# A change to a kernel

A Trainium2 kernel in raw Bass for eight cores. Each change is traced through the code before it is run; then its result is given, and at the end why.

## The inputs

From the reference program:

~~~python
D_MODEL = 1024
BATCH = 8
SEQ = 4096
DEPTH = 1
DEC_BATCH = 32
DEC_SEQ = 64
CHUNK = 64
D_MIX = 2 * D_MODEL
D_A = D_MIX // 2
GMLP_HEADS = 8
GMLP_HEAD_DIM = D_A // GMLP_HEADS
GMLP_CHUNK = 128
D_B = D_MIX - D_A
SSM_HEAD_DIM = 64
SSM_HEADS = D_B // SSM_HEAD_DIM
SSM_GROUPS = 2
SSM_STATE = 128
GN = SSM_GROUPS * SSM_STATE
CONV_W = 4
CONV_DIM = D_B + 2 * GN
SSD_CHUNK = CHUNK
D_IN_PROJ = 3 * D_A + D_B + CONV_DIM + SSM_HEADS
SPLITS = (D_A, 2 * D_A, 3 * D_A, 3 * D_A + D_B, 3 * D_A + D_B + CONV_DIM)
EPS = 1e-5
def setup_inputs(seed: int = 0) -> dict:
    key = jax.random.key(seed)
    ks = jax.random.split(key, 20)
    nrm = jax.random.normal
    dt0 = jnp.exp(jax.random.uniform(ks[12], (DEPTH, SSM_HEADS)) * (np.log(0.1) - np.log(0.001)) + np.log(0.001))
    return {
        "x_prompt": nrm(ks[0], (BATCH, SEQ, D_MODEL), jnp.float32),
        "x_sample": nrm(ks[1], (DEC_BATCH, DEC_SEQ, D_MODEL), jnp.float32),
        "state_ssm": 0.1 * nrm(ks[2], (DEPTH, DEC_BATCH, SSM_HEADS, SSM_HEAD_DIM, SSM_STATE), jnp.float32),
        "state_conv": nrm(ks[3], (DEPTH, DEC_BATCH, CONV_W - 1, CONV_DIM), jnp.float32),
        "norm_in_w": 1.0 + 0.02 * nrm(ks[4], (DEPTH, D_MODEL), jnp.float32),
        "w_in": nrm(ks[5], (DEPTH, D_MODEL, D_IN_PROJ), jnp.float32) * D_MODEL ** -0.5,
        "gmlp_ln_w": 1.0 + 0.02 * nrm(ks[6], (DEPTH, D_A), jnp.float32),
        "gmlp_ln_b": 0.02 * nrm(ks[7], (DEPTH, D_A), jnp.float32),
        "gmlp_ws": nrm(ks[8], (DEPTH, GMLP_HEADS, GMLP_CHUNK, GMLP_CHUNK), jnp.float32) * GMLP_CHUNK ** -0.5,
        "gmlp_bs": 1.0 + 0.02 * nrm(ks[9], (DEPTH, GMLP_HEADS, GMLP_CHUNK), jnp.float32),
        "conv_w": nrm(ks[10], (DEPTH, CONV_W, CONV_DIM), jnp.float32) * CONV_W ** -0.5,
        "conv_b": 0.02 * nrm(ks[11], (DEPTH, CONV_DIM), jnp.float32),
        "dt_bias": dt0 + jnp.log(-jnp.expm1(-dt0)),
        "a_log": jnp.log(jax.random.uniform(ks[13], (DEPTH, SSM_HEADS), minval=1.0, maxval=16.0)),
        "d_skip": 1.0 + 0.02 * nrm(ks[14], (DEPTH, SSM_HEADS), jnp.float32),
        "ssm_norm_w": 1.0 + 0.02 * nrm(ks[15], (DEPTH, D_B), jnp.float32),
        "w_out": nrm(ks[16], (DEPTH, D_MIX, D_MODEL), jnp.float32) * D_MIX ** -0.5,
        "norm_f_w": 1.0 + 0.02 * nrm(ks[17], (D_MODEL,), jnp.float32),
    }
~~~

## The kernel

This version passes the check below. Parts that the changes do not touch are left out, as marked.

~~~python
import contextlib
import numpy as np
import concourse.bass as bass
import concourse.mybir as mybir
from concourse.bass_utils import run_bass_kernel_spmd
F32 = mybir.dt.float32
BF16 = mybir.dt.bfloat16
AF = mybir.ActivationFunctionType
ALU = mybir.AluOpType
AX = mybir.AxisListType
D = 1024
SEQ = 4096
NS = 4
# ... lines 14 to 27 left out
    def inc(self, ins):
        ins.then_inc(self.h, self.step)
        self.n += self.step
        return self.n
# ... lines 32 to 34 left out
        self.seen = {}
    def wait_ge(self, sem, v):
        if v > self.seen.get(sem, 0):
            self.eng.wait_ge(sem.h, v)
            self.seen[sem] = v
def v3(ap, inner):
    return ap.rearrange("p (a b) -> p a b", b=inner)
# ... lines 42 to 45 left out
def build_nc():
# ... lines 47 to 53 left out
    sssm = din("sssm", (NS, 1024, 128))
# ... lines 55 to 71 left out
    ossm_p = dout("ossm_p", (1024, 128))
    oconv_p = dout("oconv_p", (3, CONV))
    ossm_s = dout("ossm_s", (NS, 1024, 128))
# ... lines 75 to 80 left out
    rd = nc.dram_tensor("rd", [NTILES, 2, RDW], BF16).ap()
# ... lines 82 to 87 left out
    with es:
        def sb(name, shape, dt, scope=None):
            return (scope or es).enter_context(nc.sbuf_tensor(name, list(shape), dt))
        def sem(name, step=1):
            return Sem(nc, es, name, step)
        Wz = sb("Wz", (128, 8, D), BF16)
        Wv = sb("Wv", (128, 8, D + 16), BF16)
        xT = [sb("xT%d" % i, (128, 8, 512), BF16) for i in range(2)]
        identF = sb("identF", (128, 128), F32)
        identB = sb("identB", (128, 128), BF16)
# ... lines 98 to 105 left out
        cdp = sb("cdp", (128, 32, 16), F32)
        cds = sb("cds", (128, 4, 16), F32)
# ... lines 108 to 134 left out
        R0, R1, R2, MO = ps("R0"), ps("R1"), ps("R2"), ps("MO")
# ... lines 136 to 201 left out
        st_ov = sem("st_ov", 16)
        st_cv = sem("st_cv", 16)
# ... lines 204 to 218 left out
        dec_ready = sem("dec_ready")
# ... lines 220 to 248 left out
        z_full = sem("z_full")
        yo_full = sem("yo_full")
        st_full = sem("st_full")
        pe, act, dve, pool, sp = Eng(nc.tensor), Eng(nc.scalar), Eng(nc.vector), Eng(nc.gpsimd), Eng(nc.sync)
        Wvf = Wv[:].rearrange("p k n -> p (k n)")
        xbc = [Wvf[:, 0:3072].rearrange("p (c t) -> p c t", t=256), None]
        xtok = [Wvf[:, 3072:5632].rearrange("p (r c) -> p r c", c=1280), None]
# ... lines 256 to 292 left out
        def sp_hT(m):
# ... lines 294 to 299 left out
            T = ntok(m)
# ... lines 301 to 433 left out
        def dve_setup():
# ... lines 435 to 454 left out
            for h in range(8):
                step(nc.vector.scalar_tensor_tensor(out=Cc[:, h, :], in0=MO[:, h * 128:(h + 1) * 128], scalar=lnb_pp[:, h:h + 1],
                                                    in1=bsB[:, h * 128:(h + 1) * 128], op0=ALU.mult, op1=ALU.add))
# ... lines 458 to 460 left out
            step(nc.vector.tensor_copy(out=v3(sel[:], 64), in_=RmF[0:32, :].unsqueeze(2).to_broadcast([32, 16, 64])))
# ... lines 462 to 465 left out
            step(nc.vector.tensor_scalar(out=a_bc, in0=a_bc, scalar1=-1.0, scalar2=None, op0=ALU.mult))
            for j in range(8):
                step(nc.vector.tensor_scalar(out=diagD[:, j, :], in0=identF[:], scalar1=dsk_pp[:, j:j + 1], scalar2=None, op0=ALU.mult))
# ... lines 469 to 485 left out
        def pe_project():
            for m in range(NB):
                n, T = ntil(m), ntok(m)
                X = xT[m % 2]
# ... lines 490 to 493 left out
                def block(k, W, c, wsem, full):
# ... lines 495 to 499 left out
                    full.inc(ins)
# ... lines 501 to 527 left out
                for h in range(8):
# ... lines 529 to 537 left out
                    elif h == 1:
# ... lines 539 to 547 left out
            for q, (tl, w) in enumerate(((tailp, 3), (tails, 12))):
                for c in range(12):
# ... lines 550 to 553 left out
                    ins = nc.tensor.matmul(ring[kk][0:w, (c % 4) * 128:(c % 4 + 1) * 128], lhsT=tl[:, c, :], rhs=identF[:],
# ... lines 555 to 570 left out
        def pe_agT(m):
            pe.wait_ge(AG_ready, m + 1)
            for i in range(ntil(m)):
                ins = nc.tensor.matmul(MO[0:64, 512 + i * 128:512 + (i + 1) * 128], lhsT=AG4[:, i, :], rhs=identF[:],
# ... lines 575 to 581 left out
        def act_dec(m):
            n = ntil(m)
            act.wait_ge(warg_ready, m + 1)
            nc.scalar.activation(out=wdec[:, 4 * m:4 * m + n, :], in_=v3(warg[:, 0:16 * n], 16), func=AF.Exp)
            if m < 8:
                dec_ready.inc(nc.scalar.activation(out=cdp[:, 4 * m:4 * m + 4, :], in_=v3(tot[:], 16), func=AF.Exp))
            else:
                dec_ready.inc(nc.scalar.activation(out=cds[:], in_=v3(totq[:], 16), func=AF.Exp))
        def act_project():
# ... lines 591 to 593 left out
            for m in range(NB):
# ... lines 595 to 599 left out
                for i in range(n):
                    t = 4 * m + i
                    b = t % 2
                    R = (R0, R1, R2)[i % 3]
# ... lines 604 to 617 left out
                def conv_in(c):
                    k = 2 * n + (3 * c if c < 8 else 16 + c)
                    P = ring[k % 6][:, 0:T]
# ... lines 621 to 623 left out
                    nc.scalar.activation(out=acc[:, c % 3, 0:T], in_=P, func=AF.Identity, scale=cwb[:, c, 3:4], bias=cwb[:, c, 4:5])
                    act.wait_ge(carry_done, m + 1)
                    if m == 7:
                        nc.scalar.copy(out=tailp[:, c, :], in_=P[:, 509:512])
                    if m == 8:
                        nc.scalar.copy(out=tails[:, c, :].rearrange("p (b k) -> p b k", k=3), in_=v3(P, 64)[:, :, 61:64])
                        xraw_ready.inc(nc.scalar.copy(out=raws[:, c, :, 3:67], in_=v3(P, 64)))
                    else:
                        xraw_ready.inc(nc.scalar.copy(out=raw[:, c, 3:515], in_=P))
# ... lines 633 to 657 left out
        def dve_decay(m):
# ... lines 659 to 662 left out
            dve.wait_ge(dec_ready, m)
            nc.vector.tensor_copy(out=acu[:, 0:w], in_=MO[:, 512:512 + w])
            if m == 8:
                q4 = totq[:].rearrange("p (a b h) -> p a b h", b=2, h=16)
                nc.vector.tensor_copy(out=q4[:, :, 0, :], in_=v3(MO[:, 640:672], 16))
                nc.vector.tensor_copy(out=q4[:, :, 1, :], in_=v3(MO[:, 128:160], 16))
            dve.wait_ge(dve_own, dve_own.inc(nc.vector.tensor_copy(out=tot[:, 0:w], in_=MO[:, 576:576 + w])))
            dve.wait_ge(agT_full, m)
            nc.vector.tensor_copy(out=AG4[:, 0:n, 0:32].rearrange("p a (r h) -> p a r h", h=16),
                                  in_=v3(acu[:, 0:w], 16).unsqueeze(2).to_broadcast([128, n, 2, 16]))
            dve.wait_ge(lnd_ready, m + 1)
            dve.wait_ge(dve_own, dve_own.inc(nc.vector.tensor_tensor(out=Gt[:, 0:w], in0=lnd[:, 0:w], in1=acu[:, 0:w], op=ALU.subtract)))
            AG_ready.inc(nc.vector.tensor_copy(out=AG4[:, 0:n, 32:64].rearrange("p a (r h) -> p a r h", h=16),
                                               in_=v3(Gt[:, 0:w], 16).unsqueeze(2).to_broadcast([128, n, 2, 16])))
            warg_ready.inc(nc.vector.tensor_tensor(out=warg[:, 0:w], in0=Gt[:, 0:w], in1=tot[:, 0:w], op=ALU.add))
        def dve_split(m):
            T = ntok(m)
            P = MO[0:64, 512:512 + T]
            dve.wait_ge(agT_full, m + 1)
            dve.wait_ge(dve_own, dve_own.inc(nc.vector.tensor_copy(out=Vhi[:, 0:T], in_=P)))
            dve.wait_ge(dve_own, dve_own.inc(nc.vector.tensor_tensor(out=Vlo[:, 0:T], in0=P, in1=Vhi[:, 0:T], op=ALU.subtract)))
            dve.wait_ge(dve_own, dve_own.inc(nc.vector.tensor_scalar(out=Vlo[:, 0:T], in0=Vlo[:, 0:T], scalar1=ml, scalar2=None, op0=ALU.mult)))
            dve.wait_ge(st_ag, ST_AG * m)
            ag_ready.inc(nc.vector.scalar_tensor_tensor(out=Vag[:, 0:T], in0=Vhi[:, 0:T], scalar=mh, in1=Vlo[:, 0:T], op0=ALU.mult, op1=ALU.add))
        def dve_project():
            dve.wait_ge(pe_pro, 4)
            for m in range(NB):
                n, T = ntil(m), ntok(m)
                for i in range(n):
                    t = 4 * m + i
                    b = t % 2
                    R = (R0, R1, R2)[i % 3]
# ... lines 695 to 704 left out
                    nb_ready.inc(nc.vector.scalar_tensor_tensor(out=nb[b], in0=mv[b][:, 0:1], scalar=-1.0, in1=rv[b], op0=ALU.mult, op1=ALU.mult))
# ... lines 706 to 710 left out
                dve.wait_ge(dve_own, dve_own.inc(nc.vector.tensor_tensor(out=v3(dtr[:, 0:w], 16), in0=v3(MO[:, 0:w], 16),
                                                                        in1=dtb_bc.unsqueeze(1).to_broadcast([128, n, 16]), op=ALU.add)))
                dtr_ready.inc(nc.vector.scalar_tensor_tensor(out=sp1[:, 0:w], in0=dtr[:, 0:w], scalar=-1.0, in1=dtr[:, 0:w],
                                                             op0=ALU.mult, op1=ALU.min))
                def conv(c):
# ... lines 716 to 718 left out
                    else:
                        A = v3(acc[:, c % 3, 0:T], 64)
                    for k in range(3):
                        src = raw[:, c, k:k + T] if m < 8 else raws[:, c, :, k:k + 64]
                        ins = nc.vector.scalar_tensor_tensor(out=A, in0=src, scalar=cwb[:, c, k:k + 1], in1=A, op0=ALU.mult, op1=ALU.add)
# ... lines 724 to 726 left out
                for h in range(8):
# ... lines 728 to 733 left out
                    if h == 1:
                        dve.wait_ge(sp_ready, m + 1)
                        dve.wait_ge(lnd_ready, m)
                        dve.wait_ge(dve_own, dve_own.inc(nc.vector.scalar_tensor_tensor(out=dtv[:, 0:w], in0=dtr[:, 0:w], scalar=0.0,
                                                                                       in1=sp1[:, 0:w], op0=ALU.max, op1=ALU.add)))
                        nc.vector.tensor_scalar(out=dtc[:, 0:w], in0=dtv[:, 0:w], scalar1=1e-37, scalar2=None, op0=ALU.max)
                        dve.wait_ge(actot_full, m)
                        dA_ready.inc(nc.vector.tensor_tensor(out=v3(dA[:, 0:w], 16), in0=v3(dtv[:, 0:w], 16),
                                                             in1=a_bc.unsqueeze(1).to_broadcast([128, n, 16]), op=ALU.mult))
                    if h == 3 and m < 8:
                        dve.wait_ge(ld_stg, 16 * (m + 1))
                        dve.wait_ge(st_stb, 16 * m)
                        stb_ready.inc(nc.vector.tensor_scalar(out=stb[:], in0=stg[:], scalar1=snw_pp[:, m:m + 1], scalar2=None, op0=ALU.mult))
# ... lines 747 to 749 left out
                    ug_ready.inc(nc.vector.tensor_tensor(out=ug[h % 2][:, 0:T], in0=ring[(k + 2) % 6][:, 0:T], in1=sg[h % 2][:, 0:T], op=ALU.mult))
                    dve.wait_ge(mix_full, 8 * m + h + 1)
                    Pm = MO[:, (h % 2) * 512:(h % 2) * 512 + T]
                    if m < 8:
                        o3, p3, c3 = v3(mx[:, h % 2, 0:T], 128), v3(Pm, 128), Cc[:, h, :].unsqueeze(1).to_broadcast([128, 4, 128])
                    else:
                        o3, p3, c3 = v3(mx[:, h % 2, 0:T], 64), v3(Pm, 64), Cc[:, h, 0:64].unsqueeze(1).to_broadcast([128, 4, 64])
                    mx_ready.inc(nc.vector.scalar_tensor_tensor(out=o3, in0=p3, scalar=lnw_pp[:, h:h + 1], in1=c3, op0=ALU.mult, op1=ALU.add))
                for c in range(8, 12):
                    conv(c)
            for q, (dst, w) in enumerate(((acc[:, :, :].rearrange("p a b -> p (a b)"), 3), (XF[:, 2:4, :].rearrange("p a b -> p (a b)"), 12))):
# ... lines 761 to 763 left out
                for kk in range(3):
                    ins = nc.vector.tensor_copy(out=dst[0:w, kk * 512:(kk + 1) * 512], in_=ring[3 * q + kk][0:w, :])
                cvo_ready.inc(ins)
        def pool_project():
# ... lines 768 to 772 left out
            for m in range(NB):
# ... lines 774 to 780 left out
                if m == 8:
                    for i in range(2):
                        pool.wait_ge(ovx_ready, i + 1)
                        pool.wait_ge(ld_ln, 32)
                        pool.wait_ge(pool_own, pool_own.inc(nc.gpsimd.tensor_tensor(out=XF[:, i, :], in0=XF[:, i, :], in1=XF[:, 2, :], op=ALU.mult)))
                        ov_ready.inc(nc.gpsimd.tensor_tensor(out=XF[:, i, :], in0=XF[:, i, :], in1=XF[:, 3, :], op=ALU.add))
                for h in range(8):
# ... lines 788 to 793 left out
                    aT_ready.inc(nc.gpsimd.tensor_tensor(out=aTr[h % 4][:, 0:T], in0=mx[:, h % 2, 0:T], in1=ug[h % 2][:, 0:T], op=ALU.mult))
        def sp_ag(m):
# ... lines 796 to 799 left out
            for s in range(2):
                dst = rd[4 * m:4 * m + n, s, :].rearrange("t (r c) -> r t c", c=2176)[:, :, 0:128]
                st_ag.inc(nc.sync.dma_start(out=dst, in_=v3(Vag[16 * s:16 * s + 16, 0:T], 128)))
        ST_AG = 48
        def sp_xT(m):
            T = ntok(m)
# ... lines 806 to 808 left out
            else:
                sp.wait_ge(x_full, 108)
                sp.wait_ge(z_full, max(0, 8 * (m - 1)))
            ld_xT[(m + 1) % 2].inc(nc.sync.dma_start_transpose(out=xT[(m + 1) % 2][:, :, 0:T], in_=hd[512 * m:512 * m + T, :]))
        def sp_dec(f):
# ... lines 814 to 816 left out
            elif f > 1:
# ... lines 818 to 820 left out
            tk = slice(512 * m + c0, 512 * m + c0 + 256)
            ld_dec[s].inc(nc.sync.dma_start(out=LG[s][32:64, :], in_=agd[32:64, tk]))
            ld_dec[s].inc(nc.sync.dma_start(out=VA[s], in_=agd[0:32, tk]))
        def sp_half(f):
# ... lines 825 to 829 left out
            elif f > 1:
                sp.wait_ge(yo_full, 2 * (2 * f - 2))
            ld_xbc[s].inc(nc.sync.dma_start(out=xbc[s], in_=actd[m, :, :, c0:c0 + 256].rearrange("c p t -> p c t")))
            if f > 1:
                sp.wait_ge(st_full, 2 * (2 * f - 2))
            ld_xtok[s].inc(nc.sync.dma_start_transpose(out=xtok[s], in_=actd[m, 0:10, :, c0:c0 + 256].rearrange("c p t -> (c p) t")))
# ... lines 836 to 844 left out
        def sp_project():
            sp.wait_ge(pool_pro, POOL_PRO)
            for m in range(NB):
# ... lines 848 to 858 left out
                st_zero.inc(nc.sync.dma_start(out=rd[4 * m:4 * m + n].rearrange("t s (r c) -> (t s r c)", c=2176).rearrange("(p a f) -> p a f", p=128, f=544),
                                              in_=zer[:].unsqueeze(1).to_broadcast([128, n, 544])))
# ... lines 861 to 865 left out
                if m == 8:
                    for i in range(2):
                        sp.wait_ge(ov_ready, i + 1)
                        st_ov.inc(nc.sync.dma_start(out=ov_s[i * 128:(i + 1) * 128, :], in_=XF[:, i, :]))
# ... lines 870 to 891 left out
            st_cv.inc(nc.sync.dma_start(out=oconv_p, in_=acc[0:3, :, :].rearrange("p a b -> p (a b)")))
            sp.wait_ge(cvo_ready, 2)
            st_cv.inc(nc.sync.dma_start(out=oconv_s, in_=XF[0:12, 2:4, :].rearrange("p a b -> p (a b)")[:, 0:CONV]))
# ... lines 895 to 900 left out
        xhat = sb("xhat", (128, 4, D), BF16, esA)
# ... lines 902 to 909 left out
        stg = sb("stg", (128, D), F32, esA)
        stb = sb("stb", (128, D), BF16, esA)
# ... lines 912 to 917 left out
        Wo = sb("Wo", (128, 16, D), BF16)
        xbc[1] = sb("xbc1", (128, 12, 256), BF16)[:]
        xtok[1] = sb("xtok1", (128, 2, 1280), BF16)[:]
# ... lines 921 to 925 left out
        Et = [sb("Et%d" % i, (128, D), F32) for i in range(2)]
# ... lines 927 to 939 stand in the diff
        junkB = sb("junkB", (128, D), BF16)
# ... lines 941 to 948 left out
        ld_aT = [sem("ld_aT%d" % i, 16) for i in range(2)]
# ... lines 950 to 956 stand in the diff
        CB_full = sem("CB_full")
# ... lines 958 to 975 left out
        hdec_ready = sem("hdec_ready")
# ... lines 977 to 983 stand in the diff
            for s, v in ((x_full, 108), (mix_full, 72), (tailT_full, 2), (actot_full, 9), (act_ready, 108), (mx_ready, 72), (cvo_ready, 2),
                         (aT_ready, 72), (st_h[0], 16 * 17), (st_h[1], 16 * 17), (st_zero, 144), (st_stb, 128), (st_cv, 32), (st_ov, 32)):
                e.wait_ge(s, v)
            for s in st_act:
# ... lines 988 to 1000 stand in the diff
            O = [MO[:, 0:512], MO[:, 512:1024]]
            read_P = [(cvo_ready, 1), (cvo_ready, 1)]
# ... lines 1003 to 1005 left out
            def z_block(m, zb):
                T, b, X = ntok(m), zb % 2, xT[(m + 1) % 2]
                pe.wait_ge(ld_wz, 128)
                pe.wait_ge(ld_xT[(m + 1) % 2], 16 * (m // 2 + 5))
                pe.wait_ge(*read_P[b])
                for k in range(8):
                    ins = nc.tensor.matmul(P[b][:, 0:T], lhsT=Wz[:, k, zb * 128:(zb + 1) * 128], rhs=X[:, k, 0:T], start=(k == 0), stop=(k == 7))
                z_full.inc(ins)
                read_P[b] = (silz_ready, 8 * m + zb + 1)
            def cb(t, b):
# ... lines 1016 to 1018 left out
                tk = slice(128 * r, 128 * r + 128)
                for g in range(2):
                    ins = nc.tensor.matmul(Q[b][:, g * 128:(g + 1) * 128], lhsT=xbc[f % 2][:, 8 + g, tk], rhs=xbc[f % 2][:, 10 + g, tk],
# ... lines 1022 to 1033 left out
            def expo(t):
                f, r = t // 2, t % 2
                pe.wait_ge(ld_dec[f % 2], 32 * (f // 2 + 1))
                for b in range(2):
                    pe.wait_ge(*read_P[b])
                    for q in range(4):
                        k = 4 * b + q
                        ins = nc.tensor.matmul(P[b][:, q * 128:(q + 1) * 128], lhsT=sel[:, k * 128:(k + 1) * 128],
                                               rhs=VA[f % 2][:, 128 * r:128 * r + 128], start=True, stop=True)
                    E_full.inc(ins)
                    read_P[b] = (E_ready, 2 * t + b + 1)
            def inner(t, g):
                f, r = t // 2, t % 2
                tk = slice(128 * r, 128 * r + 128)
                pe.wait_ge(*read_Y[0])
                for q in range(4):
                    k = 4 * g + q
                    nc.tensor.matmul(R2[:, q * 128:(q + 1) * 128], lhsT=diagD[:, k, :], rhs=xbc[f % 2][:, k, tk], start=(q == 0), stop=False,
# ... lines 1052 to 1054 left out
                for q in range(8):
                    hd_ = 8 * g + q
                    p0 = 64 * (q % 2)
                    ins = nc.tensor.matmul(R2[p0:p0 + 64, (q // 2) * 128:(q // 2 + 1) * 128], lhsT=xtok[f % 2][:, r, hd_ * 64:(hd_ + 1) * 64],
                                           rhs=Mt[t % 2][:, hd_ * 128:(hd_ + 1) * 128], start=False, stop=(q == 7), skip_group_check=True)
# ... lines 1060 to 1083 stand in the diff
                for k in range(8):
                    ins = nc.tensor.matmul(Q[b][:, 0:128], lhsT=bT[t % 2][:, k, :], rhs=bT[t % 2][:, k, :], start=(k == 0), stop=(k == 7))
# ... lines 1086 to 1097 left out
            def out_b(t, c):
                pe.wait_ge(*read_O[c])
                for k in range(8):
# ... lines 1101 to 1119 stand in the diff
            for g in range(4):
                decay(0, g, (g + 1) % 2)
            expo(0)
            for t in range(35):
# ... lines 1124 to 1142 left out
                if t + 1 < 34:
                    expo(t + 1)
# ... lines 1145 to 1167 stand in the diff
                act.wait_ge(z_full, 8 * m + zb + 1)
                act.wait_ge(b_ready, max(0, 8 * (m - 1)))
                silz_ready.inc(nc.scalar.activation(out=silz[m % 2][:, zb, 0:T], in_=R0[:, (zb % 2) * 512:(zb % 2) * 512 + T], func=AF.Silu))
# ... lines 1171 to 1175 left out
            def eexp(t):
                for b in range(2):
                    act.wait_ge(E_full, 2 * t + b + 1)
# ... lines 1179 to 1190 stand in the diff
                act.wait_ge(xb_ready, max(0, 2 * (t - 1)))
                act.wait_ge(act_own, act_own.inc(nc.scalar.activation(out=dst, in_=src, func=AF.Ln, scale=1.0 / 1024, bias=epsc)))
                ready.inc(nc.scalar.activation(out=dst, in_=dst, func=AF.Exp, scale=-0.5))
            def final(t):
                act.wait_ge(xb_ready, 2 * t + 2)
                act.wait_ge(sq3_done, t)
                sq3_done.inc(nc.scalar.activation(out=junkB[:], in_=XR[t % 3][:], func=AF.Square, accum_out=sg3[t % 2]))
                act.wait_ge(sq3_done, t + 1)
# ... lines 1199 to 1210 stand in the diff
            act_lnd(8)
            for g in range(4):
                lexp(0, g)
# ... lines 1214 to 1219 stand in the diff
                        lexp(t + 1, g)
                if t >= 32:
# ... lines 1222 to 1226 left out
                    eexp(t + 1)
                if 1 <= t < 35:
# ... lines 1229 to 1246 stand in the diff
                k = 2 * t + g
                dve.wait_ge(yo_full, k + 1)
                dve.wait_ge(E_ready, k + 1)
                yoe_ready.inc(nc.vector.tensor_tensor(out=ye[g][:], in0=R2[:, 512:1024], in1=Et[t % 2][:, g * 512:(g + 1) * 512], op=ALU.mult))
                dve.wait_ge(yoe_ready, k + 1)
                dve.wait_ge(yd_full, k + 1)
                ydd_ready.inc(nc.vector.tensor_tensor(out=R2[:, 0:512], in0=R2[:, 0:512], in1=ye[g][:], op=ALU.add))
# ... lines 1254 to 1256 left out
                b_ready.inc(nc.vector.tensor_tensor(out=bT[t % 2][:, 4 * g:4 * g + 4, :], in0=v3(R2[:, 0:512], 128),
                                                    in1=silz[m % 2][:, 4 * g:4 * g + 4, 128 * p:128 * p + 128], op=ALU.mult))
            def cb_mask(t):
                tri = triF if t < 32 else triS
                dve.wait_ge(CB_full, t + 1)
                CBm_ready.inc(nc.vector.tensor_tensor(out=CBm[t % 2][:], in0=v3(R1[:, 0:256], 128),
                                                      in1=tri[:].unsqueeze(1).to_broadcast([128, 2, 128]), op=ALU.mult))
            def m_half(t, g):
                M3 = v3(Mt[t % 2][:, g * 1024:(g + 1) * 1024], 128)
                dve.wait_ge(CBm_ready, t + 1)
                dve.wait_ge(L_ready, 4 * t + 2 * g + 2)
                M_ready.inc(nc.vector.scalar_tensor_tensor(out=M3, in0=M3, scalar=3.0e38, in1=CBm[t % 2][:, g:g + 1, :].to_broadcast([128, 8, 128]),
                                                           op0=ALU.min, op1=ALU.mult))
            def add_a(t, c):
# ... lines 1271 to 1273 left out
                xa_ready.inc(nc.vector.tensor_tensor(out=X, in0=MO[:, c * 512:(c + 1) * 512], in1=X, op=ALU.add))
            def add_b(t, c):
# ... lines 1276 to 1279 left out
                xb_ready.inc(nc.vector.scalar_tensor_tensor(out=X, in0=MO[:, c * 512:(c + 1) * 512], scalar=rs2[t % 2], in1=X,
                                                            op0=ALU.mult, op1=ALU.add))
            def diag(t):
                dve.wait_ge(gram_full, t + 1)
                dve.wait_ge(rs2_ready, max(0, t - 1))
                dve.wait_ge(diag_ready, t)
# ... lines 1286 to 1301 stand in the diff
                dve.wait_ge(pairs_set, 4)
                nc.vector.tensor_copy(out=LG[b][64:128, :], in_=pairs[64:128, :])
# ... lines 1304 to 1310 stand in the diff
            dve_decay(8)
            for t in range(35):
# ... lines 1313 to 1324 left out
                if t + 1 < 34:
                    m_half(t + 1, 1)
# ... lines 1327 to 1361 stand in the diff
            step(nc.gpsimd.memset(pairs[:], 1.0))
            step(nc.gpsimd.affine_select(out=v3(pairs[:], 128), in_=v3(pairs[:], 128), pattern=[[0, 2], [1, 128]], compare_op=ALU.is_ge,
                                         fill=0.0, base=128, channel_multiplier=-2))
            pairs_set.inc(nc.gpsimd.affine_select(out=v3(pairs[:], 128), in_=v3(pairs[:], 128), pattern=[[0, 2], [-1, 128]], compare_op=ALU.is_ge,
# ... lines 1366 to 1371 left out
                                         fill=-30000.0, base=63, channel_multiplier=0))
            pairs_set.inc(nc.gpsimd.memset(pairs[0:64, :], 0.0))
# ... lines 1374 to 1381 stand in the diff
                    pool.wait_ge(sc_ready, t - 1)
                    pool.wait_ge(ld_nf, 16)
                    fin_ready.inc(nc.gpsimd.tensor_tensor(out=XR[(t - 2) % 3][:], in0=XR[(t - 2) % 3][:], in1=nf_bc[:], op=ALU.mult))
# ... lines 1385 to 1388 left out
        def sp_scan():
# ... lines 1390 to 1399 left out
            for t in range(37):
# ... lines 1401 to 1407 left out
                    sp_rfl(t + 2)
                if t % 2 == 1 and t < 30:
# ... lines 1410 to 1434 stand in the diff
        dve_scan()
# ... lines 1436 to 1439 left out
def kernel(x_prompt, x_sample, state_ssm, state_conv, norm_in_w, w_in, gmlp_ln_w, gmlp_ln_b, gmlp_ws, gmlp_bs,
# ... lines 1441 to 1453 left out
    for c in range(n):
# ... lines 1455 to 1457 left out
        m["sssm"] = f(np.asarray(state_ssm)[0, NS * c:NS * (c + 1)].reshape(NS, 1024, 128))
# ... lines 1459 to 1464 left out
    ssm_p = np.stack([R[c]["ossm_p"].reshape(16, 64, 128) for c in range(n)], 0)[None]
    conv_p = np.stack([R[c]["oconv_p"] for c in range(n)], 0)[None]
    ssm_s = np.concatenate([R[c]["ossm_s"].reshape(NS, 16, 64, 128) for c in range(n)], 0)[None]
# ... lines 1468 to 1471 left out
~~~

## The check

Each version is built for the chip and then run in the instruction-level simulator with its race detector on. The run must end, and the outputs must be finite and agree with the reference within bounds. A version can fail by a data race, a semaphore race, a deadlock, NaN or inf, wrong values, a read of memory that it has not written, or a refusal by the build. The simulator fills memory that was never written with NaN and refuses most reads of bytes that still belong to an earlier tile.

## Change 1, to the kernel above

~~~diff
--- before.py
+++ after.py
@@ -927,13 +927,14 @@
         Mt = [sb("Mt%d" % i, (128, 2048), BF16) for i in range(2)]
         CBm = [sb("CBm%d" % i, (128, 2, 128), BF16) for i in range(2)]
         xdd = [sb("xdd%d" % i, (128, D), BF16) for i in range(2)]
-        hTf = [sb("hTf%d" % i, (128, D), F32) for i in range(3)]
-        hTb = [sb("hTb%d" % i, (128, D), BF16) for i in range(2)]
+        hTf = sb("hTf", (128, D), F32)
+        hTb = [sb("hTb%d" % i, (128, D), BF16) for i in range(5)]
+        SSb = sb("SSb", (128, D), BF16)
+        cdpp = sb("cdpp", (128, 4, 8), F32)
         ye = [sb("ye%d" % i, (128, 512), F32) for i in range(2)]
         bT = [sb("bT%d" % i, (128, 8, 128), BF16) for i in range(2)]
         XR = [sb("XR%d" % i, (128, D), F32) for i in range(3)]
-        SS, SSo = [[xT[b][:].rearrange("p k t -> p (k t)").bitcast(F32)[:, q * 1024:(q + 1) * 1024].rearrange("p (j n) -> p j n", n=128)
-                    for q in range(2)] for b in range(2)]
+        SS = [xT[s // 2][:].rearrange("p k t -> p (k t)").bitcast(F32)[:, (s % 2) * 1024:(s % 2 + 1) * 1024] for s in range(4)]
         pairs = sb("pairs", (128, 256), BF16)
         late = sb("late", (128, 2, 128), BF16)
         nf_bc = sb("nf_bc", (128, D), F32)
@@ -950,7 +951,7 @@
         ld_xr = [sem("ld_xr%d" % i, 16) for i in range(3)]
         st_y = [sem("st_y%d" % i, 16) for i in range(3)]
         ld_ss = [sem("ld_ss%d" % i, 16) for i in range(2)]
-        st_ss = [sem("st_ss%d" % i, 16) for i in range(2)]
+        st_ss = sem("st_ss", 16)
         rows_set = sem("rows_set")
         pairs_set = sem("pairs_set")
         silz_ready = sem("silz_ready")
@@ -977,7 +978,13 @@
         h_done = sem("h_done")
         hTb_ready = sem("hTb_ready")
         xdd_ready = sem("xdd_ready")
-        init_full = sem("init_full")
+        cdpp_ready = sem("cdpp_ready")
+        ssb_ready = sem("ssb_ready")
+        sdec_ready = sem("sdec_ready")
+        sT_full = sem("sT_full")
+        sTb_ready = sem("sTb_ready")
+        sst_full = sem("sst_full")
+        sadd_done = sem("sadd_done")
         fin_full = sem("fin_full")
         ss_ready = sem("ss_ready")
         def first_phase_over(e):
@@ -988,13 +995,8 @@
                 e.wait_ge(s, 16 * 36)
             for s in st_aT:
                 e.wait_ge(s, 16 * 18)
-        def states(t):
-            if t < 32:
-                return [(t, 0, 0, slice(0, 128))]
-            return [(32 + 2 * (t - 32) + q, 1 + q, q, slice(64 * q, 64 * q + 64)) for q in range(2)]
-        H_START = {0: 1, 32: 66, 33: 67, 34: 72, 35: 73}
         def h_add(n, g):
-            return (2 * n + 2 if n < 32 else {32: 68, 33: 70, 34: 74, 35: 76}[n]) + g
+            return 2 * n + 2 + g
         def pe_scan():
             P = [R0[:, 0:512], R0[:, 512:1024]]
             Q = [R1[:, 0:512], R1[:, 512:1024]]
@@ -1060,24 +1062,40 @@
                 yd_full.inc(ins)
                 read_Y[0] = (b_ready, 2 * t + g + 1)
                 pe.wait_ge(*read_Y[1])
-                for n, _, hb_, tq in states(t):
-                    pe.wait_ge(hTb_ready, 2 * n + g + 1)
-                    w = tq.stop - tq.start
+                w = 128 if t < 32 else 64
+                for s in range(128 // w):
+                    n = 0 if t < 32 else 2 * (t - 32) + s
+                    if t < 32:
+                        pe.wait_ge(hTb_ready, 2 * t + g + 1)
+                    else:
+                        pe.wait_ge(sTb_ready, n + 1)
+                    H = hTb[0] if t < 32 else hTb[1 + n]
                     for q in range(4):
                         k = 4 * g + q
-                        ins = nc.tensor.matmul(R2[:, 512 + q * 128 + tq.start:512 + q * 128 + tq.stop], lhsT=hTb[hb_][:, k * 128:(k + 1) * 128],
-                                               rhs=xbc[f % 2][:, 10 + g, 128 * r + tq.start:128 * r + tq.start + w], start=True, stop=True)
+                        ins = nc.tensor.matmul(R2[:, 512 + q * 128 + w * s:512 + q * 128 + w * (s + 1)], lhsT=H[:, k * 128:(k + 1) * 128],
+                                               rhs=xbc[f % 2][:, 10 + g, 128 * r + w * s:128 * r + w * (s + 1)], start=True, stop=True)
                 yo_full.inc(ins)
                 read_Y[1] = (yoe_ready, 2 * t + g + 1)
             def state(t):
                 f, r = t // 2, t % 2
                 pe.wait_ge(xdd_ready, t + 1)
-                for n, _, _, tq in states(t):
-                    for g in range(2):
-                        pe.wait_ge(*read_P[g])
-                        st_full.inc(nc.tensor.matmul(P[g], lhsT=xtok[f % 2][tq, r, 1024 + g * 128:1152 + g * 128],
-                                                     rhs=xdd[t % 2][tq, g * 512:(g + 1) * 512], start=True, stop=True))
-                        read_P[g] = (h_done, h_add(n, g))
+                for g in range(2):
+                    pe.wait_ge(*read_P[g])
+                    st_full.inc(nc.tensor.matmul(P[g], lhsT=xtok[f % 2][:, r, 1024 + g * 128:1152 + g * 128],
+                                                 rhs=xdd[t % 2][:, g * 512:(g + 1) * 512], start=True, stop=True))
+                    read_P[g] = (h_done, h_add(t, g))
+            def stream_state(t, s):
+                f, r, n = t // 2, t % 2, 2 * (t - 32) + s
+                tq = slice(64 * s, 64 * s + 64)
+                pe.wait_ge(xdd_ready, t + 1)
+                for b in range(2):
+                    pe.wait_ge(*read_P[b])
+                for j in range(8):
+                    g = j // 4
+                    ins = nc.tensor.matmul(R0[:, j * 128:(j + 1) * 128], lhsT=xdd[t % 2][tq, j * 128:(j + 1) * 128],
+                                           rhs=xtok[f % 2][tq, r, 1024 + g * 128:1152 + g * 128], start=True, stop=True)
+                sst_full.inc(ins)
+                read_P[0] = read_P[1] = (sadd_done, n + 1)
             def gram(t, b):
                 pe.wait_ge(b_ready, 2 * t + 2)
                 pe.wait_ge(*read_Q[b])
@@ -1101,19 +1119,19 @@
                     ins = nc.tensor.matmul(O[c], lhsT=bT[t % 2][:, k, :], rhs=Wo[:, 8 + k, c * 512:(c + 1) * 512], start=(k == 0), stop=(k == 7))
                 b_full.inc(ins)
                 read_O[c] = (xb_ready, 2 * t + c + 1)
-            def turn(src, full, reader):
+            def turn(src, eye, full, reader):
                 for b in range(2):
                     pe.wait_ge(*read_P[b])
                 for j in range(8):
-                    ins = nc.tensor.matmul(R0[:, j * 128:(j + 1) * 128], lhsT=src(j), rhs=identF[:], start=True, stop=True)
+                    ins = nc.tensor.matmul(R0[:, j * 128:(j + 1) * 128], lhsT=src[:, j * 128:(j + 1) * 128], rhs=eye[:], start=True, stop=True)
                 full.inc(ins)
                 read_P[0] = read_P[1] = reader
-            def state_in(q):
-                pe.wait_ge(ld_ss[q % 2], 16 * (q // 2 + 1))
-                turn(lambda j: SS[q % 2][:, j, :], init_full, (h_done, H_START[32 + q]))
-            def state_out(n, buf):
-                pe.wait_ge(h_done, h_add(n, 1))
-                turn(lambda j: hTf[buf][:, j * 128:(j + 1) * 128], fin_full, (ss_ready, n - 31 + 1))
+            def stream_in(n):
+                pe.wait_ge(ssb_ready, n + 1)
+                turn(SSb, identB, sT_full, (sTb_ready, n + 1))
+            def state_out():
+                pe.wait_ge(h_done, h_add(31, 1))
+                turn(hTf, identF, fin_full, (ss_ready, 1))
             for zb in range(8):
                 z_block(0, zb)
             cb(0, 0)
@@ -1145,23 +1163,22 @@
                 if t >= 1:
                     out_a(t - 1, 1)
                     gram(t - 1, 1)
-                if t < 34:
+                if t < 32:
                     state(t)
+                elif t < 34:
+                    stream_state(t, 0)
                 if t >= 1:
                     out_b(t - 1, 0)
                     out_b(t - 1, 1)
+                if t in (32, 33):
+                    stream_state(t, 1)
+                if t in (29, 30):
+                    stream_in(t - 29)
                 if t == 31:
-                    state_out(31, 0)
-                    state_in(0)
-                    state_in(1)
+                    state_out()
                 if t == 32:
-                    state_out(32, 1)
-                    state_out(33, 2)
-                    state_in(2)
-                    state_in(3)
-                if t == 33:
-                    state_out(34, 1)
-                    state_out(35, 2)
+                    stream_in(2)
+                    stream_in(3)
         def act_scan():
             def silu_z(m, zb):
                 T = ntok(m)
@@ -1179,12 +1196,11 @@
                     act.wait_ge(yoe_ready, max(0, 2 * (t - 1)))
                     E_ready.inc(nc.scalar.activation(out=Et[t % 2][:, 512 * b:512 * b + 512], in_=R0[:, b * 512:b * 512 + 512], func=AF.Exp))
             def state_copy(t):
-                for n, hf_, hb_, _ in states(t):
-                    for g in range(2):
-                        act.wait_ge(h_done, H_START[n] if n == 0 or n > 31 else h_add(n - 1, g))
-                        if t > 0:
-                            act.wait_ge(yo_full, 2 * (t - 1) + g + 1)
-                        hTb_ready.inc(nc.scalar.copy(out=hTb[hb_][:, g * 512:(g + 1) * 512], in_=hTf[hf_][:, g * 512:(g + 1) * 512]))
+                for g in range(2):
+                    act.wait_ge(h_done, 1 if t == 0 else h_add(t - 1, g))
+                    if t > 0:
+                        act.wait_ge(yo_full, 2 * (t - 1) + g + 1)
+                    hTb_ready.inc(nc.scalar.copy(out=hTb[0][:, g * 512:(g + 1) * 512], in_=hTf[:, g * 512:(g + 1) * 512]))
             def rstd2(t):
                 src, dst, ready = sg2[t % 2], rs2[t % 2], rs2_ready
                 act.wait_ge(diag_ready, t + 1)
@@ -1199,12 +1215,12 @@
                 act.wait_ge(act_own, act_own.inc(nc.scalar.activation(out=rs3[t % 2], in_=sg3[t % 2], func=AF.Ln, scale=1.0 / 1024, bias=epsc)))
                 act.wait_ge(act_own, act_own.inc(nc.scalar.activation(out=rs3[t % 2], in_=rs3[t % 2], func=AF.Exp, scale=-0.5)))
                 sc_ready.inc(nc.scalar.activation(out=XR[t % 3][:], in_=XR[t % 3][:], func=AF.Identity, scale=rs3[t % 2]))
-            def ss_copy(n):
-                q = (n - 31) % 2
-                act.wait_ge(fin_full, n - 31 + 1)
-                act.wait_ge(z_full, 72)
-                act.wait_ge(st_ss[q], 16 * ((n - 31) // 2))
-                ss_ready.inc(nc.scalar.copy(out=SSo[q].rearrange("p j n -> p (j n)"), in_=R0[:]))
+            def stream_copy(n):
+                act.wait_ge(sT_full, n + 1)
+                sTb_ready.inc(nc.scalar.copy(out=hTb[1 + n][:], in_=R0[:]))
+            def ss_copy():
+                act.wait_ge(fin_full, 1)
+                ss_ready.inc(nc.scalar.copy(out=hTf[:], in_=R0[:]))
             first_phase_over(act)
             for zb in range(8):
                 silu_z(0, zb)
@@ -1214,6 +1230,10 @@
             eexp(0)
             state_copy(0)
             act_dec(8)
+            act.wait_ge(dec_ready, 9)
+            cd4 = cds[:].rearrange("p s (j t) -> p t s j", t=2)
+            nc.scalar.copy(out=cdpp[0:64, :, :], in_=cd4[0:64, 0, :, :])
+            cdpp_ready.inc(nc.scalar.copy(out=cdpp[64:128, :, :], in_=cd4[64:128, 1, :, :]))
             for t in range(36):
                 if t + 1 < 34:
                     for g in range(4):
@@ -1229,18 +1249,15 @@
                     rstd2(t - 1)
                 if t + 1 < 32:
                     state_copy(t + 1)
+                if t in (29, 30):
+                    stream_copy(t - 29)
                 if t == 31:
-                    ss_copy(31)
-                    state_copy(32)
+                    ss_copy()
                 if t == 32:
-                    ss_copy(32)
-                    ss_copy(33)
-                    state_copy(33)
+                    stream_copy(2)
+                    stream_copy(3)
                 if 2 <= t < 32:
                     final(t - 2)
-                if t == 33:
-                    ss_copy(34)
-                    ss_copy(35)
         def dve_scan():
             def y_half(t, g):
                 m, p = t // 4, t % 4
@@ -1286,16 +1303,15 @@
                 dve.wait_ge(dve_own, dve_own.inc(nc.vector.tensor_tensor(out=dgj[:], in0=R1[:, 512:640], in1=identF[:], op=ALU.mult)))
                 diag_ready.inc(nc.vector.tensor_reduce(out=sg2[t % 2], in_=dgj[:], axis=AX.X, op=ALU.add))
             def state_add(t):
-                for n, hf_, _, _ in states(t):
-                    for g in range(2):
-                        H = hTf[hf_][:, g * 512:(g + 1) * 512]
-                        dve.wait_ge(hdec_ready, n + 1)
-                        dve.wait_ge(st_full, 2 * n + g + 1)
-                        h_done.inc(nc.vector.tensor_tensor(out=H, in0=R0[:, g * 512:(g + 1) * 512], in1=H, op=ALU.add))
-            def state_init(q):
-                dve.wait_ge(init_full, q + 1)
-                dve.wait_ge(fin_full, 0 if q < 2 else q)
-                h_done.inc(nc.vector.tensor_copy(out=hTf[1 + q % 2][:], in_=R0[:]))
+                for g in range(2):
+                    H = hTf[:, g * 512:(g + 1) * 512]
+                    dve.wait_ge(hdec_ready, t + 1)
+                    dve.wait_ge(st_full, 2 * t + g + 1)
+                    h_done.inc(nc.vector.tensor_tensor(out=H, in0=R0[:, g * 512:(g + 1) * 512], in1=H, op=ALU.add))
+            def stream_add(n):
+                dve.wait_ge(sdec_ready, n + 1)
+                dve.wait_ge(sst_full, n + 1)
+                sadd_done.inc(nc.vector.tensor_tensor(out=SS[n], in0=R0[:], in1=SS[n], op=ALU.add))
             first_phase_over(dve)
             for b in range(2):
                 nc.vector.memset(LG[b][0:32, :], 1.0)
@@ -1304,7 +1320,7 @@
                 nc.vector.tensor_copy(out=v3(Rfl[b][64:128, :], 128), in_=late[64:128, 0:1, :].to_broadcast([64, 16, 128]))
                 ins = nc.vector.tensor_copy(out=v3(Rfl[b][32:64, :], 128), in_=RmB[32:64, :].unsqueeze(2).to_broadcast([32, 16, 128]))
             rows_set.inc(ins)
-            h_done.inc(nc.vector.memset(hTf[0][:], 0.0))
+            h_done.inc(nc.vector.memset(hTf[:], 0.0))
             cb_mask(0)
             m_half(0, 0)
             m_half(0, 1)
@@ -1327,35 +1343,39 @@
                 if t >= 1:
                     add_a(t - 1, 1)
                     diag(t - 1)
-                if t < 34:
+                if t < 32:
                     state_add(t)
+                elif t < 34:
+                    stream_add(2 * (t - 32))
                 if t >= 1:
                     add_b(t - 1, 0)
                     add_b(t - 1, 1)
+                if t in (32, 33):
+                    stream_add(2 * (t - 32) + 1)
                 if t in (30, 31):
                     dve.wait_ge(D_full, 4 * t + 4)
                     dve.wait_ge(ld_rfl[t % 2], 32 * (t // 2 + 1))
                     rows_set.inc(nc.vector.tensor_copy(out=v3(Rfl[t % 2][64:128, :], 128), in_=late[64:128, 1:2, :].to_broadcast([64, 16, 128])))
-                if t == 31:
-                    state_init(0)
-                    state_init(1)
-                if t == 32:
-                    state_init(2)
-                    state_init(3)
         def pool_scan():
             def x_decayed(t):
                 f, r = t // 2, t % 2
                 pool.wait_ge(ld_xtok[f % 2], 16 * (f // 2 + 1))
                 pool.wait_ge(dec_ready, t // 4 + 1)
-                pool.wait_ge(st_full, 2 * (t - 1) if t >= 2 else 0)
+                if 2 <= t < 34:
+                    pool.wait_ge(st_full, 2 * (t - 1))
                 xdd_ready.inc(nc.gpsimd.tensor_tensor(out=v3(xdd[t % 2][:], 64), in0=v3(xtok[f % 2][:, r, 0:1024], 64),
                                                       in1=wdec[:, t, :].unsqueeze(2).to_broadcast([128, 16, 64]), op=ALU.mult))
             def state_decay(t):
-                for n, hf_, _, _ in states(t):
-                    cd = cdp[:, t, :] if n < 32 else cds[:, n - 32, :]
-                    pool.wait_ge(hTb_ready, 2 * n + 2)
-                    hdec_ready.inc(nc.gpsimd.tensor_tensor(out=v3(hTf[hf_][:], 64), in0=v3(hTf[hf_][:], 64),
-                                                           in1=cd.unsqueeze(2).to_broadcast([128, 16, 64]), op=ALU.mult))
+                pool.wait_ge(hTb_ready, 2 * t + 2)
+                hdec_ready.inc(nc.gpsimd.tensor_tensor(out=v3(hTf[:], 64), in0=v3(hTf[:], 64),
+                                                       in1=cdp[:, t, :].unsqueeze(2).to_broadcast([128, 16, 64]), op=ALU.mult))
+            def stream_begin(n):
+                pool.wait_ge(ld_ss[n // 2], 32)
+                pool.wait_ge(cdpp_ready, 1)
+                pool.wait_ge(sT_full, n)
+                ssb_ready.inc(nc.gpsimd.tensor_copy(out=SSb[:], in_=SS[n]))
+                sdec_ready.inc(nc.gpsimd.tensor_tensor(out=v3(SS[n], 128), in0=v3(SS[n], 128),
+                                                       in1=cdpp[:, n, :].unsqueeze(2).to_broadcast([128, 8, 128]), op=ALU.mult))
             first_phase_over(pool)
             def step(ins):
                 pool.wait_ge(pool_own, pool_own.inc(ins))
@@ -1374,8 +1394,13 @@
             pairs_set.inc(nc.gpsimd.memset(late[0:64, :, :], 0.0))
             x_decayed(0)
             for t in range(36):
-                if t < 34:
+                if t < 32:
                     state_decay(t)
+                if t in (29, 30):
+                    stream_begin(t - 29)
+                if t == 32:
+                    stream_begin(2)
+                    stream_begin(3)
                 if t + 1 < 34:
                     x_decayed(t + 1)
                 if t >= 2:
@@ -1410,25 +1435,25 @@
                     sp_dec((t + 3) // 2)
                 if t % 4 == 0 and t // 4 + 2 <= 8:
                     sp_xT(t // 4 + 2)
-                if t == 28:
-                    sp.wait_ge(z_full, 64)
+                if t in (28, 31):
+                    b = 0 if t == 28 else 1
+                    sp.wait_ge(z_full, 64 + 8 * b)
                     for q in range(2):
-                        ld_ss[q].inc(nc.sync.dma_start(out=SS[q], in_=sssm[q].rearrange("(j p) n -> p j n", p=128)))
-                if t == 32:
-                    for q in range(2):
-                        sp.wait_ge(init_full, q + 1)
-                        ld_ss[q].inc(nc.sync.dma_start(out=SS[q], in_=sssm[2 + q].rearrange("(j p) n -> p j n", p=128)))
+                        s = 2 * b + q
+                        ld_ss[b].inc(nc.sync.dma_start(out=v3(SS[s], 128), in_=sssm[s].rearrange("(j p) n -> p j n", p=128)))
                 if t >= 3:
                     sp.wait_ge(fin_ready, t - 2)
                     st_y[t % 3].inc(nc.sync.dma_start(out=yout(t - 3), in_=XR[t % 3][:]))
                 if t < 34:
                     sp.wait_ge(st_y[t % 3], 16 * (t // 3))
                     ld_xr[t % 3].inc(nc.sync.dma_start(out=XR[t % 3][:], in_=xin(t)))
-                for n in ([31] if t == 32 else [32, 33] if t == 33 else [34, 35] if t == 34 else []):
-                    sp.wait_ge(ss_ready, n - 31 + 1)
-                    dst = ossm_p if n == 31 else ossm_s[n - 32]
-                    st_ss[(n - 31) % 2].inc(nc.sync.dma_start(out=dst.rearrange("(j p) n -> p j n", p=128), in_=SSo[(n - 31) % 2]))
-            for s in st_y + st_ss + [st_cv, st_ov]:
+                if t == 32:
+                    sp.wait_ge(ss_ready, 1)
+                    st_ss.inc(nc.sync.dma_start(out=ossm_p.rearrange("(j p) n -> p j n", p=128), in_=v3(hTf[:], 128)))
+                for n in ([0] if t == 33 else [1, 2] if t == 34 else [3] if t == 35 else []):
+                    sp.wait_ge(sadd_done, n + 1)
+                    st_ss.inc(nc.sync.dma_start(out=ossm_s[n].rearrange("(j p) n -> p j n", p=128), in_=v3(SS[n], 128)))
+            for s in st_y + [st_ss, st_cv, st_ov]:
                 sp.wait_ge(s, s.n)
         pool_scan()
         act_scan()
~~~

### Trace

1. The diff, hunk by hunk.
- Buffers: `hTf` goes from three to one, `hTb` from two to five, `SSb` and `cdpp` are new, `SS` becomes four 1024-float views of `xT`, and `SSo` is gone.
- Semaphores: `st_ss` becomes one. `init_full` goes; `cdpp_ready`, `ssb_ready`, `sdec_ready`, `sT_full`, `sTb_ready`, `sst_full` and `sadd_done` come.
- Helpers: `states` and `H_START` go, and `h_add` is linear.
- PE: `inner` takes `hTb[0]` or `hTb[1 + n]`; `state` covers t < 32; `stream_state` is added; `turn` takes an identity; `stream_in` runs at t = 29, 30, 32 and `state_out` only at 31.
- ACT: single `state_copy`, four `stream_copy`, one `ss_copy` into `hTf`, two copies into `cdpp`.
- DVE: `stream_add` replaces the stream part of `state_add`; `state_init` goes.
- Pool: `stream_begin` at t = 29, 30, 32; the `st_full` wait is limited to t < 34.
- SP: loads at t = 28 and 31, one store at 32, stream stores at 33 to 35.

2. Space. `hTf` frees 8192 bytes per partition, `hTb` adds 6144, `SSb` 2048, `cdpp` 4*8*4 = 128. Growth is 128 bytes; the full total cannot be formed. Semaphores grow by 7 - 2 = 5; their total is not printed either.

3. `SS` over `xT`. An `xT` half holds 8*512 bf16 = 2048 floats, so `s % 2` selects 1024 each. `z_block` reads `xT[(m + 1) % 2]`: m = 7 reads `xT[0]`, m = 8 reads `xT[1]`. Could a load overwrite a live operand? SP waits `64 + 8 * b`: 64 covers m = 0..7 before `xT[0]`, 72 covers m = 8 before `xT[1]`.

4. Can the wait for 72 at SP t = 31 hang? The z calls in the PE loop are left out. The `silu_z` of m = 8 asks only `b_ready` 56, which tile 27 gives. At SP t = 31 the work behind the wait is `ld_xr` of tile 31, which `add_a(31)` uses at DVE t = 32, and the store of tile 28. `sp_rfl(33)` stands ahead of it. No printed line makes m = 8 need what follows.

5. `ld_ss[b]` receives two DMAs, 32 in all, and Pool waits `ld_ss[n // 2], 32`. The Trainium skill's DMA page warns that partial counts of shared semaphores prove nothing; here the wait is for the entire count.

6. `cdpp`. `cds` is (128, 4, 16) and `"p s (j t) -> p t s j"` selects head 2j + t. Row j*128 + p is head 2j for p < 64 and 2j + 1 above, as the two copies write. `cds` already served as a per-head factor along every state partition, so its values repeat across partitions. ACT waits `dec_ready, 9`, which its own preceding `act_dec(8)` supplies. Only the second copy increments; ACT is strict FIFO by the TensorE page of the Trainium skill, so the first is finished then.

7. `stream_begin`. For n = 0 (t = 29), `ssb_ready` becomes 1 and `SS[0]` is scaled. For n = 1 the wait `sT_full, n` asks 1, so PE has read `SSb`. The copy reads `SS[n]` and the multiply then writes the same partitions; each Q7 core keeps to its own partitions in both. Operands are all SBUF, legal for Pool.

8. `stream_in`. `turn(SSb, identB, ...)` gives R0[n, j*128 + p] = state row j*128 + p, in bf16 by bf16, with fp32 out. `stream_copy(n)` puts it into `hTb[1 + n]`, a buffer written once, so no earlier reader exists. `inner(32)` waits `sTb_ready` 1 and 2; `inner(33)` waits 3 and 4.

9. R0 reuse. At t = 29 `state(29)` leaves `read_P = (h_done, 60 + g)`; `stream_in(0)` waits both and leaves `(sTb_ready, 1)`. At t = 31 `state_out` waits `h_add(31, 1)` = 65; `h_done` is 1 after the memset plus 2 per tile, 65 after tile 31. It leaves `(ss_ready, 1)`, and `expo(33)` waits on that at t = 32. `stream_state(32, 0)` waits for the E reads, `stream_state(32, 1)` for `sadd_done` 1, `stream_in(2)` for 2, `stream_in(3)` for `sTb_ready` 3, and `stream_state(33, 0)` for 4. Every R0 write has its reader counted.

10. Does Pool block at t = 32? `stream_begin(3)` waits `sT_full` 3, given by `stream_in(2)` at the end of PE t = 32. Ahead of that PE needs `xdd_ready` 33 (Pool t = 31), `sadd_done` 1 and 2 (DVE t = 32, using `sdec_ready` 1 and 2 from t = 29, 30) and `ssb_ready` 3, issued just earlier on Pool. `x_decayed(33)` comes later, but only `stream_state(33, ...)` needs it. The ring does not close.

11. ACT at t = 29 and 32. `stream_copy(0)` follows `rstd2(28)` and `state_copy(30)`, so `add_b(28)` can proceed. PE's `stream_in(0)` needs Pool's step at t = 29, which precedes Pool's `sc_ready` wait; `final(27)` after the copy is therefore not needed first. At t = 32 `rstd2(31)` precedes the copies, so DVE reaches `stream_add(1)`.

12. `stream_state` values. `xdd` rows of the stream by `xtok` columns 1024 + g*128 give R0[p, j*128 + n] with g = j // 4, the layout of `SS[n]`. Both operands start at partition 0 or 64 alike. `start=True, stop=True` on separate columns accumulates nothing. `stream_add` has one PSUM input and one SBUF input.

13. Remaining `st_full` users. It now ends at 64. `x_decayed(32)` asks 62, `x_decayed(33)` asks 64; `sp_half(16)` asks 60 for tiles up to 29. None exceeds 64, and t = 34 is never reached.

14. `hTf` at the end. `ss_copy` writes it after `fin_full`, which follows PE's reading of all eight blocks; PE itself waited for `state_add(31)`. Pool's decay precedes that via `hdec_ready`, and `state_copy(31)` precedes Pool's decay via `hTb_ready`. SP stores after `ss_ready` 1. The dropped ACT waits `z_full, 72` and `st_ss` protected `SSo`, which no longer exists.

15. Stores: `sadd_done` 1 at t = 33, 2 and 3 at 34, 4 at 35. `st_ss` reaches 80 and only that total is awaited. DVE reaches `stream_add(3)` at t = 33.

16. Weighing. No printed line yields a fault. The riskiest new access is the reuse of `xT[1]` by the SP load at t = 31, closed by `sp.wait_ge(z_full, 64 + 8 * b)`; the R0 hand-over is closed by the `read_P` pairs. What stays open is 128 bytes of space, five semaphores and the unseen z schedule. The forecast is a pass.

Verdict before the run: it passes the check (chance of passing: 84 in 100).

### Result

The version passed the check. It also gave the right result on a Trainium2 chip.

## Why change 1 passed

A near version failed with a data race:

~~~text
RaceCondition: Serialization hazard (Pool instruction with Q7 core 4 reading SBUF partitions 64-79 then Pool instruction with Q7 core 0 reading SBUF partitions 64-79): the earlier instruction is Pool instruction #168 and engine Pool is only synchronized with Pool instructions through #166 when the current instruction issues; two Q7 cores both reading, or both writing, the same 16 SBUF partitions at the same time can corrupt data and hang the Pool engine (seen on trn2 hardware). Make the Pool engine wait for the earlier instruction's completion before it issues the current one.
Earlier instruction:
[cut]
~~~

From that version to this one:

~~~diff
--- before.py
+++ after.py
@@ -1231,4 +1231,8 @@
             state_copy(0)
             act_dec(8)
+            act.wait_ge(dec_ready, 9)
+            cd4 = cds[:].rearrange("p s (j t) -> p t s j", t=2)
+            nc.scalar.copy(out=cdpp[0:64, :, :], in_=cd4[0:64, 0, :, :])
+            cdpp_ready.inc(nc.scalar.copy(out=cdpp[64:128, :, :], in_=cd4[64:128, 1, :, :]))
             for t in range(36):
                 if t + 1 < 34:
@@ -1368,4 +1372,5 @@
             def stream_begin(n):
                 pool.wait_ge(ld_ss[n // 2], 32)
+                pool.wait_ge(cdpp_ready, 1)
                 pool.wait_ge(sT_full, n)
                 ssb_ready.inc(nc.gpsimd.tensor_copy(out=SSb[:], in_=SS[n]))
@@ -1392,10 +1397,4 @@
                 if t < 32:
                     state_decay(t)
-                if t == 2:
-                    pool.wait_ge(dec_ready, 9)
-                    cd4 = cds[:].rearrange("p s (j t) -> p t s j", t=2)
-                    nc.gpsimd.tensor_copy(out=cdpp[0:64, :, :], in_=cd4[0:64, 0, :, :])
-                    cdpp_ready.inc(nc.gpsimd.tensor_copy(out=cdpp[64:128, :, :], in_=cd4[64:128, 1, :, :]))
-                    pool.wait_ge(cdpp_ready, 1)
                 if t in (29, 30):
                     stream_begin(t - 29)
~~~

The riskiest place is the fill of `cdpp`, whose second half starts at partition 64. The message states the deciding rule: two Q7 cores must not read, or write, the same 16 partitions at once, so Pool must wait for the earlier instruction first. Cores are counted from the operand's start partition.

In the near version both copies ran on Pool at t = 2, after `state_decay(2)`. A copy from `cd4[64:128, 1, :, :]` gives partitions 64-79 to core 0, while an instruction starting at partition 0 gives them to core 4. That matches the message's pair. Its text is cut, so instruction #168 is likely the full-width multiply in `state_decay(2)`; `cdpp[0:64, :, :]` reaches only cores 0 to 3. `pool.wait_ge(dec_ready, 9)` waits for ACT, not for Pool, and `pool.wait_ge(cdpp_ready, 1)` came after both copies.

Here `nc.scalar.copy` fills both halves, so no Q7 core takes part, and `pool.wait_ge(cdpp_ready, 1)` in `stream_begin` orders the fill before Pool's multiply. The Pool instructions printed in the scan loop take operands from partition 0, which keeps each core on the same partitions. In particular, the `SSb` copy and the multiply of `SS[n]` need no wait between them on this account.

The trace in hindsight. The forecast was right. Step 6 decided the place that mattered: it traced both `cdpp` copies on ACT and the wait on `dec_ready`. It did not see why they belong on ACT, since the half starting at partition 64 was never weighed against Pool's core mapping. Step 7 argued that each core keeps to its own partitions, which holds because both operands start at partition 0.

Steps 4 and 16 left the unseen z schedule open, and step 2 the space and semaphore totals; the passing run settles these for the build and the simulated run. The recounts hold: 128 bytes of growth, five more semaphores, `h_done` 65, `st_full` 64, `st_ss` 80.

To carry over. When a change adds a Pool instruction on a partition range that does not start where its Pool neighbours start, recount the Q7 cores from each start partition and look for a wait on the earlier Pool instruction's completion. If the work runs on another engine instead, check the semaphore that hands its result to Pool.
